# A change to a kernel

A Trainium2 kernel in raw Bass. Each change is traced through the code before it is run; then its result is given, and at the end why.

## The inputs

From the reference program:

~~~python
D_MODEL = 2048
BATCH = 1
SEQ = 256
DEPTH = 1
HEAD_DIM = 64
D_MIX = D_MODEL
N_MIX_HEADS = D_MIX // HEAD_DIM
N_CONV_GROUPS = N_MIX_HEADS // 4
N_FOX_HEADS = (N_MIX_HEADS - N_CONV_GROUPS) // 2
N_NSA_HEADS = N_MIX_HEADS - N_CONV_GROUPS - N_FOX_HEADS
NSA_GROUP = 4
N_NSA_KV = N_NSA_HEADS // NSA_GROUP
D_FOX = N_FOX_HEADS * HEAD_DIM
D_NSA = N_NSA_HEADS * HEAD_DIM
D_NSA_KV = N_NSA_KV * HEAD_DIM
D_CONV = N_CONV_GROUPS * HEAD_DIM
IN_SPLITS = (D_FOX, D_FOX, D_FOX, N_FOX_HEADS,
             D_NSA, D_NSA_KV, D_NSA_KV, D_NSA_KV, D_NSA_KV, D_NSA_KV, D_NSA_KV, 3 * N_NSA_HEADS,
             D_CONV, D_CONV)
D_IN = sum(IN_SPLITS)
D_FF = 4 * D_MODEL
Q_BLOCK = 128
CMP_LEN = 32
CMP_STRIDE = 16
SEL_LEN = 64
N_SEL = 16
WINDOW = 512
CONV_WIDTH = 31
N_BUCKETS = 32
MAX_DISTANCE = 128
EPS = 1e-6
NEG = -1e30
BIG = 1e9
kernel_name = "hybrid_fox_nsa_conformer_adaln_trunk"
_drawn_inputs = setup_inputs
def setup_inputs(seed: int = 0) -> dict:
    key = jax.random.key(seed)
    ks = jax.random.split(key, 24)
    n = jax.random.normal
    f32 = jnp.float32
    L, Dh = CMP_LEN, HEAD_DIM
    return {
        "x": n(ks[0], (BATCH, SEQ, D_MODEL), f32),
        "c": n(ks[1], (BATCH, D_MODEL), f32),
        "w_mod": n(ks[2], (DEPTH, D_MODEL, 6 * D_MODEL), f32) * (0.5 * D_MODEL ** -0.5),
        "b_mod": n(ks[3], (DEPTH, 6 * D_MODEL), f32) * 0.02,
        "norm1_g": 1.0 + 0.05 * n(ks[4], (DEPTH, D_MODEL), f32),
        "w_in": n(ks[5], (DEPTH, D_MODEL, D_IN), f32) * D_MODEL ** -0.5,
        "b_f": jax.random.uniform(ks[6], (DEPTH, N_FOX_HEADS), f32, 3.0, 6.0),
        "w_cmp_k": n(ks[7], (DEPTH, L, Dh, Dh), f32) * (L * Dh) ** -0.5,
        "w_cmp_v": n(ks[8], (DEPTH, L, Dh, Dh), f32) * (L * Dh) ** -0.5,
        "pos_cmp": n(ks[9], (DEPTH, L, Dh), f32) * 0.5,
        "conv_w": n(ks[10], (DEPTH, CONV_WIDTH, D_CONV), f32) * CONV_WIDTH ** -0.5,
        "conv_b": n(ks[11], (DEPTH, D_CONV), f32) * 0.02,
        "conv_ln_g": 1.0 + 0.05 * n(ks[12], (DEPTH, D_CONV), f32),
        "conv_ln_b": n(ks[13], (DEPTH, D_CONV), f32) * 0.02,
        "w_out": n(ks[14], (DEPTH, D_MIX, D_MODEL), f32) * D_MIX ** -0.5,
        "norm2_g": 1.0 + 0.05 * n(ks[15], (DEPTH, D_MODEL), f32),
        "w_mlp1": n(ks[16], (DEPTH, D_MODEL, D_FF), f32) * D_MODEL ** -0.5,
        "w_mlp2": n(ks[17], (DEPTH, D_FF, D_MODEL), f32) * D_FF ** -0.5,
        "rel_bias": n(ks[18], (N_BUCKETS, N_NSA_HEADS), f32) * 0.5,
        "final_g": 1.0 + 0.05 * n(ks[19], (D_MODEL,), f32),
    }
def setup_inputs(seed=0):
    import zlib
    import numpy as np
    out = dict(_drawn_inputs(seed))
    spreads = {}
    factors = {'norm1_g': 6.885,
     'b_f': 4.004,
     'conv_b': 29.718,
     'conv_ln_g': 24.863,
     'conv_ln_b': 62.929,
     'rel_bias': 2.702,
     'norm2_g': 4.973,
     'pos_cmp': 3.029}
    for name, (base, spread) in spreads.items():
        noise = np.random.default_rng([zlib.crc32(name.encode()), seed]).standard_normal(out[name].shape)
        drawn = base * np.exp(spread * noise) if base else spread * noise
        out[name] = __import__('jax').numpy.asarray(drawn.astype(out[name].dtype))
    for name, factor in factors.items():
        out[name] = (out[name] * factor).astype(out[name].dtype)
    return out
~~~

## The kernel

This version passes the check below. Parts that the changes do not touch are left out, as marked.

~~~python
import math
from contextlib import ExitStack
import numpy as np
import concourse.bass as bass
from concourse import mybir
P = 128
D = 2048
S = 256
TT = S // P
KT = D // P
FF = 4 * D
HD = 64
NFOX = 12
NNSA = 12
# ... lines 15 to 18 left out
CMP_LEN = 32
CONV_W = 31
CT = 4
D_CONV = CT * P
GW = 512
TAIL = 176
NB = 32
NEG = -1e30
SCALE = 8.0
EPS = 1e-6
QUARTERS = 4
HALVES = 8
N_IN = 11
# ... lines 32 to 35 left out
CA, CG, FV, FE, NQ, NS, NC, FA, FB, FC, TL = range(N_IN)
STRAIGHT = (FV, FE, TL)
OPEN_LONG = {FA: 3, FB: 0, FC: 1, TL: 2}
OPEN_LATE = {CA: 3, CG: 0, FV: 1, FE: 2}
UNITS = [(g, 0, 1, g % 4, True, g not in OPEN_LONG) for g in range(N_IN)]
# ... lines 41 to 44 left out
UNITS += [(g, 3, 1, i, True, True) for g, i in ((FA, 0), (FB, 1), (FC, 0))]
UNITS += [(g, 1, 3, i, True, True) for g, i in ((NQ, 1), (NS, 0), (NC, 1))]
UNITS += [(TL, 3, 1, 0, True, True)]
N_UNITS = len(UNITS)
COPIED = [u for u, (g, q, n, _, _, closed) in enumerate(UNITS) if closed and q + n < 4]
ADDED = [u for u, (g, q, n, _, _, closed) in enumerate(UNITS) if closed and q + n == 4]
BEFORE = [max((w for w in range(u) if UNITS[w][3] == UNITS[u][3]), default=None) for u in range(N_UNITS)]
IN_QUARTERS = [(g, q) for g, first, n, *_ in UNITS for q in range(first, first + n)]
N_IN_Q = len(IN_QUARTERS)
# ... lines 54 to 59 stand in the diff
G_OUT = N_IN
G_MLP = G_OUT + 4
N_GROUPS = G_MLP + 8 * QUARTERS
# ... lines 63 to 70 left out
FOX_STEPS = NFOX + 1
# ... lines 72 to 110 left out
def branch_of(a):
    return (a - NFOX) // 4 % 2
def head_of(a):
    return 4 * group_of(a) + a % 4
def pairs(step):
    first, count, t = (0, NFOX, step) if step < FOX_STEPS else (NFOX, 2 * NNSA, step - FOX_STEPS)
    if t % 2:
        return None, first + t - 1, None
    return first + t if t < count else None, None, first + t - 2 if t else None
MOD_FIRST = 8
# ... lines 121 to 127 stand in the diff
LATE_MODS = (4, 5, 6, 7, 9, 11, 12, 14, 15, 17, 18, 20)
assert MOD_FIRST + sum(MODS_AT.values()) == MOD_LATE
assert MOD_LATE + len(LATE_MODS) == MOD_G2
# ... lines 131 to 141 left out
def build(nc, x_d, c_d, crow_d, wmod_d, bcol_d, bmod_d, n1_d, n2_d, fg_d, main_d, tail_d, bf_d, wck_d, wcv_d, pos_d,
          convw_d, convb_d, lng_d, lnb_d, rel_d, onehot_d, out_d):
    f32, f32r = mybir.dt.float32, mybir.dt.float32r
    ALU, ACT, AX = mybir.AluOpType, mybir.ActivationFunctionType, mybir.AxisListType
    bias_scratch = nc.dram_tensor("bias_scratch", (NNSA, BPAD), f32, kind="Internal").ap()
    ctx = ExitStack()
    with ctx:
        def sb(name, shape, dt=f32, where=ctx):
            return where.enter_context(nc.sbuf_tensor(name, shape, dt))
        def sem(name):
            return ctx.enter_context(nc.semaphore(name))
        raw = [sb(f"raw{i}", [P, 4 * GW]) for i in range(4)]
        w_hi = [sb(f"w_hi{i}", [P, 2 * GW], f32r) for i in range(4)]
        w_lo = [sb(f"w_lo{i}", [P, 2 * GW], f32r) for i in range(4)]
        mod_raw = [sb(f"mod_raw{i}", [P, D]) for i in range(2)]
# ... lines 157 to 166 left out
        b_col = sb("b_col", [P, 4 * KT])
        seen = sb("seen", [P, 1])
        c_col = sb("c_col", [P, KT])
        c_tmp = sb("c_tmp", [P, KT])
        c_act = sb("c_act", [P, KT])
        n1 = sb("n1", [P, KT])
        n2 = sb("n2", [P, KT])
        scale_h = sb("scale_h", [P, KT])
        ssq = sb("ssq", [P, 3, TT, 4])
        mean_sq = sb("mean_sq", [P, TT])
        root = sb("root", [P, TT])
        rstd = sb("rstd", [P, TT])
        newton = sb("newton", [P, TT])
        bf_b = sb("bf_b", [P, NFOX])
        convw = sb("convw", [P, CT, CONV_W])
        convb = sb("convb", [P, CT])
        table = sb("table", [P, 3])
        lng = sb("lng", [P, CT])
        lnb = sb("lnb", [P, CT])
        pos_t = sb("pos_t", [P, CMP_LEN])
        rel_t = sb("rel_t", [NB, NNSA])
# ... lines 188 to 202 left out
        K = 1024
# ... lines 204 to 213 left out
        x_a = at("x_a", 0, [P, TT, D])
        sq_a = at("sq_a", 16 * K, [P, D])
        onehot = at("onehot", 24 * K, [NB, S])
# ... lines 217 to 248 left out
        y = at("y", 48 * K, [P, TT, D])
        y_out = [raw[i] for i in range(4)]
        p_cmp_t = z_t[:, 21:24, :]
        var_b, root_b, inv_b, newton_b = (conv_in[:, i, 0:S] for i in range(4))
        quad = [ctx.enter_context(nc.psum_tensor(f"quad{i}", [P, 4 * GW], f32)) for i in range(2)]
        pair = [quad[i // 2][:, i % 2 * 2 * GW:(i % 2 + 1) * 2 * GW] for i in range(4)]
# ... lines 255 to 262 stand in the diff
        hi_done = sem("hi_done")
        lo_done = sem("lo_done")
        pe_half = sem("pe_half")
# ... lines 266 to 269 left out
        mod_step = sem("mod_step")
# ... lines 271 to 274 left out
        act_sq = sem("act_sq")
        act_root = sem("act_root")
        dve_ms = sem("dve_ms")
        rstd_ok = sem("rstd_ok")
        xn_ok = sem("xn_ok")
# ... lines 280 to 282 left out
        xt_ok = sem("xt_ok")
# ... lines 284 to 341 left out
        y_ok = sem("y_ok")
        y_ok_act = sem("y_ok_act")
        y_out_s = sem("y_out_s")
# ... lines 345 to 350 stand in the diff
                return [(conv_in[:, :, CONV_W - 1:], by_feature)]
            if g == CG:
                return [(conv_y[:, :, :], by_feature)]
# ... lines 354 to 366 left out
        def final_part(i):
            return i // 2, slice(i % 2 * (D // 2), (i % 2 + 1) * (D // 2))
        block = ctx.enter_context(nc.Block())
        @block.sync
        def _(sp):
# ... lines 372 to 408 stand in the diff
                        modulation(m, m % 2)
                        m += 1
                if turn == X2_TURN:
                    sp.wait_ge(mt_ps, 6)
                    for tt in range(TT):
                        sp.dma_start(x2[:, tt, :], x_d[tt * P:(tt + 1) * P, :]).then_inc(x2_in, 16)
# ... lines 415 to 429 left out
            sp.wait_ge(evac_dve, 4)
            sp.dma_start(acc[1][:, :], fg_d.to_broadcast([P, D])).then_inc(fg_in, 16)
            with sp.Fori(1, QUARTERS) as q:
                mlp_loads(q)
            for i in range(4):
                tt, half = i // 2, i % 2
                sp.wait_ge(y_ok_act if i % 2 else y_ok, i // 2 + 1)
                sp.dma_start(out_d[tt * P:(tt + 1) * P, half * D // 2:(half + 1) * D // 2],
                             y_out[i][:, 0:D // 2]).then_inc(y_out_s, 16)
            sp.wait_ge(y_out_s, 4 * 16)
        @block.gpsimd
        def _(pool):
# ... lines 442 to 466 left out
            for s in range(2):
                a = acc[1 - s]
                pool.wait_ge(mod_step, (1, MOD_G2 + 1)[s])
                nc.gpsimd.memset(a[:, :], 0.0).then_inc(acc_zero, 1)
                pool.wait_ge(acc_zero, s + 1)
                pool.dma_start(a[0:1, :], bmod_d[s:s + 1, :]).then_inc(acc_init[s], 16)
# ... lines 473 to 517 stand in the diff
                    A(h_f[b % 2][:, (k % 2) * S:(k % 2 + 1) * S], xn_t[:, k, :], ACT.Identity,
                      bias=m_sum[:, 2 * k:2 * k + 1], scale=scale_h[:, k:k + 1]).then_inc(h_ok, 1)
                act.wait_ge(h_ok, 2 * b + 2)
                A(act_hi[:, 2 * b:2 * b + 2, :], h_f[b % 2][:, :].rearrange("p (k t) -> p k t", k=2), ACT.Copy)\
                    .then_inc(h_hi, 1)
            def bias_rows():
                act.wait_ge(consts, 1)
                act.wait_ge(bias_ps, 1)
                A(bias_p[:, P - 1:P - 1 + S], aux[3][0:NNSA, 0:S], ACT.Copy, scale=SCALE).then_inc(bias_row, 1)
# ... lines 527 to 533 stand in the diff
            def conv_products(tap):
                if tap in SCALAR_TAPS:
                    i = SCALAR_TAPS.index(tap)
                    act.wait_ge(conv_sem, SCALAR_TAPS[i - 2] + 1 if i > 2 else 1)
                    for ct in range(CT):
                        dst = conv_y[:, ct, :] if tap == 0 else conv_p[i % 2][:, ct, :]
# ... lines 540 to 548 stand in the diff
                    last = A(score[a % 2][:, at:at + n], score[a % 2][:, at:at + n], ACT.Exp, scale=-1.0,
                             bias=neg_max[:, 2 * a + tt:2 * a + tt + 1],
                             accum_out=row_sum[:, 2 * a + tt:2 * a + tt + 1])
                last.then_inc(p_ready, 1)
            def copy_transposes(a):
# ... lines 554 to 556 left out
                A(prob_t[a % 2][:, :], head_bank[a % 2][:, 0:3 * P], ACT.Copy).then_inc(t_act, 1)
            def mix_hi(n):
                act.wait_ge(mt_ps, n + 1)
                dst = fox_hi[:, 2 * n:2 * n + 2, :] if n < 3 else nsa_hi[:, 2 * n - 6:2 * n - 4, :]
                A(dst, spare[:, :].rearrange("p (k t) -> p k t", k=2), ACT.Copy).then_inc(mt_hi, 1)
            def gate_piece(cg):
                act.wait_ge(pe_mod, cg + 1)
                A(acc[1][:, cg * GW:(cg + 1) * GW], spare[:, :], ACT.Copy).then_inc(gate_row, 1)
            def squares(n, cg, sums, junk):
                act.wait_ge(x2_sum, sums)
                for tt in range(TT):
                    A(junk[tt][:, cg * GW:(cg + 1) * GW], x2[:, tt, cg * GW:(cg + 1) * GW], ACT.Square,
# ... lines 569 to 580 stand in the diff
                if turn == TAP_HALF - 1:
                    act.wait_ge(evac_add, added(CG))
                    A(conv_y[:, :, :], conv_y[:, :, :], ACT.Sigmoid).then_inc(conv_sig, 1)
                if turn in H_AT:
                    scale_shift(H_AT[turn])
                if half is not None:
                    weight_hi_in(half)
                if step is not None:
# ... lines 589 to 596 left out
                if turn in EARLY_TURNS:
                    i = 2 + EARLY_TURNS.index(turn)
                    act.wait_ge(pe_half, EARLY_END[i])
                    A(early[i - 2][:, :], pair[EARLY_PAIR[i]][:, :], ACT.Copy).then_inc(early_ok, 1)
                if turn == LF_TURN + 1:
                    act.wait_ge(evac_add, added(FE))
                    A(gate[:, :, :], val_n[:, :, COL_G:COL_G + 3 * NNSA], ACT.Sigmoid).then_inc(gate_ok, 1)
                    act.wait_ge(lf_in, 1)
                    A(lf[1][:, :, :], lf[1][:, :, :], ACT.Exp, scale=-1.0).then_inc(lf_exp, 1)
                if turn in MIX_TURNS:
                    mix_hi(MIX_TURNS.index(turn))
                if turn == NSA_TURN - PRE_ITEMS:
                    act.wait_ge(pe_half, IN_HALVES)
# ... lines 610 to 615 left out
                    A(k_swap[HD:P, :, :], z_t[0:HD, 18:21, :], ACT.Copy).then_inc(swap_ok, 1)
                    A(k_swap[0:HD, :, :], z_t[HD:P, 18:21, :], ACT.Copy).then_inc(swap_ok, 1)
                if turn == NSA_TURN:
                    act.wait_ge(ln_var, 1)
                    A(root_b, var_b, ACT.Sqrt).then_inc(ln_root, 1)
                if turn == NSA_TURN + 4:
                    act.wait_ge(ln_y, 1)
                    A(conv_in[:, :, 0:S], conv_y[:, :, :], ACT.Sigmoid).then_inc(ln_sig, 1)
                if turn == NSA_TURN + 6:
                    act.wait_ge(conv_fin, 1)
                    for b in range(2):
                        A(conv_hi[:, 2 * b:2 * b + 2, :], conv_y[:, 2 * b:2 * b + 2, :], ACT.Copy).then_inc(mc_hi, 1)
                if turn == NSA_TURN + 7:
                    act.wait_ge(cmp_x, 3)
                    A(p_cmp[:, :, :, 0:16], s_cmp[:, :, :, :], ACT.Exp, scale=1.0 / SCALE).then_inc(cmp_exp, 1)
# ... lines 631 to 639 left out
            act.wait_ge(dve_ms, 2)
            A(root[:, :], mean_sq[:, :], ACT.Sqrt).then_inc(act_root, 1)
            act.wait_ge(rstd_ok, 2)
            for n in range(2):
                cols = slice(n * (D // 2), (n + 1) * (D // 2))
                A(xn2[:, 1, cols], x2[:, 1, cols], ACT.Copy, scale=rstd[:, 1:2]).then_inc(xn_act, 1)
            act.wait_ge(col_ok, KT // 2 + 1)
            def scale_shift2(b, source):
                if b >= 2:
                    act.wait_ge(h2_ready, b - 1)
                for k in (2 * b, 2 * b + 1):
                    A(h2_f[b % 2][:, (k % 2) * S:(k % 2 + 1) * S], source[:, (k % 2) * S:(k % 2 + 1) * S],
                      ACT.Identity, bias=m_sum[:, 2 * KT + 2 * k:2 * KT + 2 * k + 1],
                      scale=scale_h[:, k:k + 1]).then_inc(h_ok, 1)
            def normalized(b):
# ... lines 655 to 657 left out
                else:
                    A(late_tile(b), aux[b % 2][:, :], ACT.Copy).then_inc(late_ok, 1)
            def first_relu(i):
                if i:
                    act.wait_ge(u_ready, i)
                A(relu[:, :], pair[UP_PAIR[i]][:, :], ACT.Relu).then_inc(up_used, 1)
            def copy_rest(q, i):
                act.wait_ge(u_ready, q * 4 + i)
                banks = quad[i % 2][:, :].rearrange("p (m h t) -> p m h t", m=4, h=2)
                A(relu[:, :].rearrange("p (k t) -> p k t", k=4), banks[:, :, 1, :], ACT.Copy).then_inc(up_copy, 1)
# ... lines 668 to 685 left out
            def mlp_quarter(q, final=False):
                for i in range(8):
                    g = q * 8 + (G_MLP + i)
                    for j in range(HALVES):
                        if j == 4 and 1 <= i <= 4:
                            act.wait_ge(pe_half, g * 8)
# ... lines 692 to 708 left out
            act.wait_ge(dve_ms, 3)
            A(root[:, :], mean_sq[:, :], ACT.Sqrt).then_inc(act_root, 1)
            act.wait_ge(rstd_ok, 3)
            act.wait_ge(y_gain, 4)
            for i in (1, 3):
                tt, cols = final_part(i)
                A(y_out[i][:, 0:D // 2], y[:, tt, cols], ACT.Copy, scale=rstd[:, tt:tt + 1]).then_inc(y_ok_act, 1)
        @block.tensor
        def _(pe):
            mm = nc.tensor.matmul
            def feature_rows(par, j, k, kk, begin, end):
                for m in range(4):
                    out = pair[par][:, m * S:(m + 1) * S]
                    cols = slice(kk * GW + m * P, kk * GW + (m + 1) * P)
# ... lines 723 to 727 left out
            def merged_rows(par, j, k, kk, begin, end):
                for m in range(4):
                    out = quad[par][:, m * GW:(m + 1) * GW]
                    cols = slice(kk * GW + m * P, kk * GW + (m + 1) * P)
# ... lines 732 to 736 left out
            def token_rows(par, j, k, kk, a_hi, a_lo, begin, end, width=GW):
                for tt in range(TT):
                    out = pair[par][:, tt * GW:tt * GW + width]
                    cols = slice(kk * width, (kk + 1) * width)
# ... lines 741 to 746 left out
            def up_group(g, par):
                for j in range(HALVES):
                    pe.wait_ge(lo_done, g * 8 + (j + 1))
# ... lines 750 to 752 left out
                    last.then_inc(pe_half, 1)
            def down_group(q, cg, gates=False):
                g = q * 8 + (G_MLP + 4 + cg)
                for j in range(HALVES):
                    if gates and j == 6:
                        pe.wait_ge(up_used, 4 * QUARTERS)
                        pe.wait_ge(mod_step, 6 * KT + 1)
                        rows(0, [aux[n][:, :] for n in range(4)])
                    pe.wait_ge(u_ready, q * 4 + (j // 2 + 1))
                    pe.wait_ge(lo_done, g * 8 + (j + 1))
# ... lines 763 to 765 left out
                    last.then_inc(pe_half, 1)
            def half_in(n):
# ... lines 768 to 775 left out
                pe.wait_ge(lo_done, n + 1)
                for kk in range(2):
# ... lines 778 to 780 left out
                    if g in STRAIGHT:
                        last = token_rows(at, n, k, kk, act_hi, act_lo, begin, end, TAIL if g == TL else GW)
                    else:
                        last = feature_rows(at, n, k, kk, begin, end)
                last.then_inc(pe_half, 1)
            def rows(a, banks):
                for cg in range(4):
# ... lines 788 to 795 stand in the diff
                    for tt in range(TT):
                        k = 2 * b + kk
# ... lines 798 to 803 stand in the diff
                if i >= 2 and j == 0:
                    pe.wait_ge(evac_add, added((NC, TL)[i - 2]))
                elif i < 2 and j == 0:
                    pe.wait_ge(early_ok, i + 1)
                elif i == 2 and j == 6:
                    pe.wait_ge(t_act, NFOX + 2 * NNSA)
                elif i == 3 and j == 6:
# ... lines 811 to 816 left out
                pe.wait_ge(lo_done, n + 1)
# ... lines 818 to 822 left out
                last.then_inc(pe_half, 1)
# ... lines 824 to 830 left out
            def scores(first):
# ... lines 832 to 835 left out
                else:
                    pe.wait_ge(t_act, first)
# ... lines 838 to 884 left out
            def mix_transposes(n):
                if n < 3:
                    pe.wait_ge(o_used, n + 1)
                    source = mix_f[:, :, 4 * n * HD:4 * (n + 1) * HD]
                else:
                    pe.wait_ge(mix_done, n - 2)
                    source = mix_n[:, :, 4 * (n - 3) * HD:4 * (n - 2) * HD]
# ... lines 892 to 912 left out
            def gate_rows(cg):
                pe.wait_ge(mod_step, MOD_H2 + 1)
                mm(spare[:, :], ones[:, :], acc[1][:, cg * GW:(cg + 1) * GW], start=True, stop=True)\
                    .then_inc(pe_mod, 1)
            for slot, (half, step) in enumerate(SLOTS):
                if step is not None:
                    scored, transposed, summed = pairs(step)
                    if summed is not None:
                        outputs(summed)
                        outputs(summed + 1)
                    if scored is not None:
                        scores(scored)
                    if transposed is not None:
# ... lines 926 to 936 stand in the diff
                if slot == MIX_SLOTS[0]:
                    pe.wait_ge(f_sb, 1)
                    mix_transposes(0)
                if slot == MIX_SLOTS[1]:
                    pe.wait_ge(mix_ready, 1)
                    mix_transposes(1)
                if slot == MIX_SLOTS[2]:
# ... lines 944 to 1007 left out
                if slot == MIX_SLOTS[5]:
                    pe.wait_ge(mix_mul, 6)
                    mix_transposes(5)
                if half is not None:
                    if half < IN_HALVES:
                        half_in(half)
                    else:
# ... lines 1015 to 1021 stand in the diff
                elif b >= KT // 4 + 2:
                    pe.wait_ge(late_ok, b - 1 - KT // 4)
                for kk in range(2):
# ... lines 1025 to 1029 left out
            def first_up():
                normalized(0)
                for n, (i, j) in enumerate(FIRST_UP):
# ... lines 1033 to 1039 left out
                    pe.wait_ge(lo_done, G_MLP * 8 + n + 1)
# ... lines 1041 to 1043 left out
                    last.then_inc(pe_half, 1)
# ... lines 1045 to 1066 left out
        def _(dve):
            v = nc.vector
            TS, TTn, STT = v.tensor_scalar, v.tensor_tensor, v.scalar_tensor_tensor
            chain = [0]
            def link(ins):
                ins.then_inc(dve_c, 1)
                chain[0] += 1
                dve.wait_ge(dve_c, chain[0])
            def weight_lo(g, j, width=GW):
                dve.wait_ge(hi_done, g * 8 + (j + 1))
                TTn(w_lo[j % 4][:, 0:2 * width], block_half(raw, j, width),
                    w_hi[j % 4][:, 0:2 * width].bitcast(f32), ALU.subtract).then_inc(lo_done, 1)
            def modulation_column(m, src, full, arrivals):
                dve.wait_ge(full, arrivals)
                col = m if m < MOD_G1 else m - KT
                v.tensor_tensor_reduce(out=src[:, :], in0=src[:, :], in1=acc[0][:, :], scale=1.0, scalar=0.0,
                                       op0=ALU.mult, op1=ALU.add, accum_out=m_col[:, col:col + 1])\
                    .then_inc(mod_step, 1)
            def modulation_row(m, k, gate, src, full, arrivals, first=False):
                dve.wait_ge(full, arrivals)
                if first:
                    dve.wait_ge(acc_init[gate], 16)
                dve.wait_ge(mod_step, m + 1)
                out = acc[1 - gate][:, :]
# ... lines 1091 to 1097 stand in the diff
                    modulation_column(m, *source)
            def scale_shift(first, count, done, gain, at):
                dve.wait_ge(mod_step, done + 1)
                cols = slice(2 * first, 2 * (first + count))
                link(TTn(m_sum[:, cols], m_col[:, cols], b_col[:, cols], ALU.add))
# ... lines 1103 to 1111 stand in the diff
                link(TTn(newton[:, :], newton[:, :], mean_sq[:, :], ALU.mult))
                link(TS(newton[:, :], newton[:, :], -0.5, 1.5, ALU.mult, ALU.add))
                TTn(rstd[:, :], rstd[:, :], newton[:, :], ALU.mult).then_inc(rstd_ok, 1)
            dve.wait_ge(c_sig, 1)
            TTn(c_act[:, :], c_tmp[:, :], c_col[:, :], ALU.mult)
            TTn(acc[0][:, :], acc[1][:, :], acc[0][:, :], ALU.mult).then_inc(mod_step, 1)
            dve.wait_ge(mod_step, 1)
            def split_h(b):
                dve.wait_ge(h_hi, b + 1)
                src = h_f[b % 2][:, :].rearrange("p (k t) -> p k t", k=2)
# ... lines 1122 to 1134 stand in the diff
                v.tensor_copy(act_hi[:, 2 * b:2 * b + 2, :], src).then_inc(h_hi, 1)
                dve.wait_ge(h_hi, KT // 2 + b + 1)
                TTn(act_lo[:, 2 * b:2 * b + 2, :], src, act_hi[:, 2 * b:2 * b + 2, :].bitcast(f32),
                    ALU.subtract).then_inc(h2_ready, 1)
            def add_tap(tap):
# ... lines 1140 to 1143 left out
                elif tap in VECTOR_TAPS:
                    dve.wait_ge(conv_sem, tap)
                    for ct in range(CT):
                        last = STT(conv_y[:, ct, :], conv_in[:, ct, tap:tap + S], convw[:, ct, tap:tap + 1],
                                   conv_y[:, ct, :], ALU.mult, ALU.add)
                    last.then_inc(conv_sem, 1)
                elif tap > 0:
                    n = SCALAR_TAPS.index(tap)
                    dve.wait_ge(conv_tap, n + 1)
# ... lines 1153 to 1159 stand in the diff
                last.then_inc(evac_add, 1)
            def bias_of(h, tt):
                n = (tt + 1) * P
# ... lines 1163 to 1178 left out
            def outputs(unit):
# ... lines 1180 to 1195 left out
                else:
# ... lines 1197 to 1199 left out
                    if group_of(a):
                        TTn(out, out, t, ALU.add).then_inc(mix_done, 1)
# ... lines 1202 to 1204 left out
            def compress_inputs(n):
                dve.wait_ge(evac_add, added(NC))
                dve.wait_ge(pe_half, IN_HALVES)
                dst, tokens, blocks = ((0, 0, 16), (1, 16, 15))[n]
                for odd in range(2):
                    src = z_t[odd * HD:(odd + 1) * HD, 21:24, :]
# ... lines 1211 to 1229 left out
            def mix_lo(n):
                dve.wait_ge(mt_hi, n + 1)
                hi, lo, k = (fox_hi, fox_lo, 2 * n) if n < 3 else (nsa_hi, nsa_lo, 2 * n - 6)
                TTn(lo[:, k:k + 2, :], spare[:, :].rearrange("p (k t) -> p k t", k=2),
                    hi[:, k:k + 2, :].bitcast(f32), ALU.subtract).then_inc(mix_ready, 1)
            upd3 = upd[:, :].rearrange("p (t n) -> p t n", t=TT)
            bank3 = [pair[i][:, :].rearrange("p (t n) -> p t n", t=TT) for i in range(4)]
            def out_residual(i):
                dve.wait_ge(pe_half, OUT_END[i])
# ... lines 1239 to 1241 left out
                cols = slice(i * GW, (i + 1) * GW)
                gated(bank3[OUT_PAIR[i]], acc[1], cols, i)
                dve.wait_ge(evac_dve, i + 1)
                TTn(x2[:, :, cols], x2[:, :, cols], upd3, ALU.add).then_inc(x2_sum, 1)
            def early3(i):
                return early[i - 2][:, :].rearrange("p (t n) -> p t n", t=TT)
            def early_gated(i):
                dve.wait_ge(early_ok, i - 1)
                dve.wait_ge(gate_row, 4)
                cols = slice(i * GW, (i + 1) * GW)
                link(TTn(early3(i), early3(i), view(acc[1][:, cols], [[0, TT], [1, GW]]), ALU.mult))
            def early_residual(i):
                cols = slice(i * GW, (i + 1) * GW)
                link(TTn(x2[:, :, cols], x2[:, :, cols], early3(i), ALU.add))
            def gated(bank3, row, cols, done):
                gate3 = view(row[:, cols], [[0, TT], [1, GW]])
                if done:
                    dve.wait_ge(x2_sum, done)
# ... lines 1260 to 1267 stand in the diff
                if step is not None:
                    scored, _, summed = pairs(step)
                    if scored is not None:
                        bias_scores(scored)
                        bias_scores(scored + 1)
# ... lines 1273 to 1279 stand in the diff
                if half is not None:
                    weight_lo_in(half)
                if 0 < turn - TAP_HALF - 1 < CONV_W:
                    add_tap(turn - TAP_HALF - 1)
                if turn - 1 in H_AT:
                    split_h(H_AT[turn - 1])
                if turn == LF_TURN:
                    dve.wait_ge(small_in, 16 * N_SMALL)
# ... lines 1288 to 1290 left out
                if turn == LF_TURN + 2:
# ... lines 1292 to 1302 left out
                    STT(log_f[:, :, :], s, -2.0, lf[0][:, :, :], ALU.mult, ALU.add).then_inc(lf_ok, 1)
# ... lines 1304 to 1324 left out
                if turn == NSA_TURN:
                    dve.wait_ge(ln_ps, 2)
                    TS(var_b, spare[:, S:2 * S], EPS, None, ALU.add).then_inc(ln_var, 1)
# ... lines 1328 to 1415 left out
            dve.wait_ge(rstd_ok, 2)
            for n in range(2):
                cols = slice(n * (D // 2), (n + 1) * (D // 2))
                TS(xn2[:, 0, cols], x2[:, 0, cols], rstd[:, 0:1], None, ALU.mult).then_inc(xn_ok, 1)
            def first_square(i):
# ... lines 1421 to 1427 left out
                TTn(u_lo[:, tiles, :], r3, u_hi[:, tiles, :].bitcast(f32), ALU.subtract).then_inc(u_ready, 1)
            def up_sum(q, i):
# ... lines 1430 to 1432 left out
                TTn(r3, r3, banks[:, :, 0, :], ALU.add).then_inc(up_used, 1)
                dve.wait_ge(up_used, q * 4 + (i + 1))
                STT(relu[:, :], relu[:, :], 0.0, relu[:, :], ALU.max, ALU.mult).then_inc(up_square, 1)
            def up_rest(q, i):
                tiles = slice(4 * i, 4 * i + 4)
                dve.wait_ge(u_cast, q * 4 + (i - 3))
                TTn(u_lo[:, tiles, :], relu[:, :].rearrange("p (k t) -> p k t", k=4),
                    u_hi[:, tiles, :].bitcast(f32), ALU.subtract).then_inc(u_ready, 1)
            def down_sum(q, cg, first=False):
                cols = slice(cg * GW, (cg + 1) * GW)
                dve.wait_ge(pe_half, q * 64 + 8 * (G_MLP + 4 + cg + 1))
                if first:
                    v.tensor_copy(y[:, :, cols], bank3[cg]).then_inc(evac_dve, 1)
                else:
                    dve.wait_ge(evac_dve, q * 4 + (cg + 1))
                    TTn(y[:, :, cols], y[:, :, cols], bank3[cg], ALU.add).then_inc(evac_dve, 1)
            def gate_y():
                dve.wait_ge(gate_row, 8)
                dve.wait_ge(evac_dve, 4 + 4 * (QUARTERS - 1))
                for cg in range(4):
                    cols = slice(cg * GW, (cg + 1) * GW)
                    link(TTn(y[:, :, cols], y[:, :, cols], view(acc[0][:, cols], [[0, TT], [1, GW]]), ALU.mult))
                    TTn(x2[:, :, cols], x2[:, :, cols], y[:, :, cols], ALU.add).then_inc(x2_sum, 1)
                    yield
            def down_last(cg):
                cols = slice(cg * GW, (cg + 1) * GW)
                done = 4 * QUARTERS + cg + 1
                dve.wait_ge(pe_half, 8 * (N_GROUPS - 4 + cg + 1))
                gated(bank3[cg], acc[0], cols, 8 + cg)
                dve.wait_ge(evac_dve, done)
                TTn(x2[:, :, cols], x2[:, :, cols], upd3, ALU.add).then_inc(x2_sum, 1)
# ... lines 1464 to 1466 left out
            def mlp_quarter(q, final=False):
                gating = gate_y()
                for i in range(8):
                    for j in range(HALVES):
# ... lines 1471 to 1474 left out
                        if j == 4 and i == 0:
                            down_sum(q - 1, 3, isinstance(q, int) and q == 1)
# ... lines 1477 to 1481 left out
                            next(gating)
                        weight_lo(q * 8 + (G_MLP + i), j)
                        if i < 4 and j == 3:
# ... lines 1485 to 1491 stand in the diff
                if n == 5:
                    split_h2(3)
                if n - 1 in LATE_H:
# ... lines 1495 to 1498 left out
                if n % 8 == 4 and n // 8 >= 5:
                    down_sum(0, n // 8 - 5, first=True)
# ... lines 1501 to 1516 left out
            dve.wait_ge(rstd_ok, 3)
            dve.wait_ge(y_gain, 4)
            for i in (0, 2):
                tt, cols = final_part(i)
                TS(y_out[i][:, 0:D // 2], y[:, tt, cols], rstd[:, tt:tt + 1], None, ALU.mult).then_inc(y_ok, 1)
# ... lines 1522 to 1602 left out
~~~

## The check

Each version is built for the chip and then run in the instruction-level simulator with its race detector on. The run must end, and the outputs must be finite and agree with the reference within bounds. A version can fail by a data race, a semaphore race, a deadlock, NaN or inf, wrong values, a read of memory that it has not written, or a refusal by the build. The simulator fills memory that was never written with NaN and refuses most reads of bytes that still belong to an earlier tile.

## Change 1, to the kernel above

~~~diff
--- before.py
+++ after.py
@@ -54,6 +54,10 @@
 FIRST_HALF = [2 * sum(unit[2] for unit in UNITS[:u]) for u in range(N_UNITS + 1)]
 HALF_AT = [(u, j) for u, unit in enumerate(UNITS) for j in range(2 * unit[2])]
 IN_HALVES = 2 * N_IN_Q
+HALF_AT[0:8] = [(n % 4, n // 4) for n in range(8)]
+UNIT_END = [5 + u if u < 4 else FIRST_HALF[u + 1] for u in range(N_UNITS)]
+FIRST_MODS = 4
+RAW_LOADS = (2, 2, 3, 3)
 assert N_IN_Q == 4 * N_IN
 def added(g):
     return 1 + [UNITS[u][0] for u in ADDED].index(g)
@@ -121,7 +125,7 @@
 MOD_G1 = 2 * KT
 MOD_H2 = 3 * KT
 MOD_G2 = 5 * KT
-MODS_AT = {2 * q + 1: 1 + (q in (3, 8)) for q in range(30) if q != 14}
+MODS_AT = {4: 1, 6: 1} | {2 * q + 1: 1 + (q in (3, 8)) for q in range(2, 30) if q != 14}
 MODS_AT |= {FOX_AT + AHEAD + t: 1 for t in range(1, 13)}
 MODS_AT |= {NSA_TURN + t: 1 for t in (0, 1, 2, 3, 4, 5, 6, 7, 9, 11, 12, 14, 16, 18, 20, 22, 24)}
 MOD_LATE = 68
@@ -255,8 +259,9 @@
         aux = [pair[2 + i // 2][:, i % 2 * GW:(i % 2 + 1) * GW] for i in range(4)]
         head_bank, o_bank, spare = aux[0:2], aux[2], aux[3]
         c_in = sem("c_in")
+        col_in = sem("col_in")
         small_in = sem("small_in")
-        x_in = sem("x_in")
+        x_in = [sem(f"x_in{i}") for i in range(TT)]
         consts = sem("consts")
         raw_full = [sem(f"raw_full{i}") for i in range(4)]
         mod_full = [sem(f"mod_full{i}") for i in range(2)]
@@ -345,6 +350,8 @@
         N_SMALL = 10
         def block_half(tensor, j, width):
             return tensor[(j // 2) % 4][:, (j % 2) * 2 * width:(j % 2 + 1) * 2 * width]
+        def first_half(n):
+            return raw[n % 4][:, n // 4 * 2 * GW:(n // 4 + 1) * 2 * GW]
         def results_of(g, bank):
             by_feature = bank[:, :].rearrange("p (k t) -> p k t", k=4)
             if g == CA:
@@ -372,37 +379,57 @@
             def weights(g, q):
                 sp.wait_ge(lo_done, (g - 1) * 8 + 2 * q + 2)
                 sp.dma_start(raw[q][:, :], main_d[g * 4 + q, :, :]).then_inc(raw_full[q], 16)
-            def weights_in(n):
-                sp.wait_ge(mod_step, MOD_FIRST - 4 + n + 2)
-                sp.dma_start(raw[n][:, :], main_d[n, :, :]).then_inc(raw_full[n], 16)
+            def first_part(n):
+                if n in (2, 3):
+                    sp.wait_ge(mod_step, n + 2)
+                sp.dma_start(first_half(n), main_d[n % 4, :, n // 4 * 2 * GW:(n // 4 + 1) * 2 * GW])\
+                    .then_inc(raw_full[n % 4], 16)
             def modulation(m, slot):
-                if not (isinstance(m, int) and m < MOD_FIRST + 2):
-                    sp.wait_ge(mod_step, m)
+                sp.wait_ge(mod_step, m - 2 if isinstance(m, int) and m < 6 else m)
                 sp.dma_start(mod_raw[slot][:, :], wmod_d[m, :, :]).then_inc(mod_full[slot], 16)
+            sp.dma_start(c_col[:, :], c_d).then_inc(c_in, 16)
             sp.dma_start(acc[0][:, :], crow_d.to_broadcast([P, D])).then_inc(c_in, 16)
-            sp.dma_start(c_col[:, :], c_d).then_inc(c_in, 16)
-            sp.dma_start(n1[:, :], n1_d).then_inc(c_in, 16)
-            sp.dma_start(b_col[:, :], bcol_d).then_inc(c_in, 16)
+            for m in range(2):
+                sp.dma_start(mod_raw[m][:, :], wmod_d[m, :, :]).then_inc(mod_full[m], 16)
             for tt in range(TT):
-                sp.dma_start(x_a[:, tt, :], x_d[tt * P:(tt + 1) * P, :]).then_inc(x_in, 16)
-            for m in range(MOD_FIRST):
-                if m >= 4:
-                    sp.wait_ge(mod_step, m - 4 + 2)
-                sp.dma_start(raw[m % 4][:, :], wmod_d[m, :, :]).then_inc(raw_full[m % 4], 16)
+                sp.dma_start(x_a[:, tt, :], x_d[tt * P:(tt + 1) * P, :]).then_inc(x_in[tt], 16)
+            sp.dma_start(n1[:, :], n1_d).then_inc(col_in, 16)
+            sp.dma_start(b_col[:, :], bcol_d).then_inc(col_in, 16)
+            for m in range(2, 4):
+                sp.dma_start(raw[m][:, :], wmod_d[m, :, :]).then_inc(raw_full[m], 16)
+            first_part(0)
+            first_part(1)
+            loads = [(n2[:, :], n2_d),
+                     (rel_t[:, :], rel_d), (onehot[:, :], onehot_d),
+                     (bf_b[:, :], bf_d.to_broadcast([P, NFOX])), (convw[:, :, :], convw_d),
+                     (convb[:, :], convb_d), (lng[:, :], lng_d), (lnb[:, :], lnb_d),
+                     (pos_t[0:HD, :], pos_d), (pos_t[HD:P, :], pos_d)]
+            assert len(loads) == N_SMALL
+            for dst, src in loads:
+                sp.dma_start(dst, src).then_inc(small_in, 16)
+            modulation(4, 0)
+            first_part(2)
+            modulation(5, 1)
+            first_part(3)
+            modulation(6, 0)
+            first_part(4)
+            modulation(7, 1)
+            for n in range(5, 8):
+                first_part(n)
+            for n in range(2):
+                modulation(MOD_FIRST + n, n)
             def next_quarter(r):
-                sp.wait_ge(lo_done, 2 * (r - 4) + 2)
+                sp.wait_ge(lo_done, r + 1 if r < 8 else 2 * (r - 4) + 2)
                 g, q = IN_QUARTERS[r] if r < N_IN_Q else (None, None)
                 if g == TL:
                     sp.dma_start(raw[r % 4][:, 0:4 * TAIL], tail_d[q, :, :]).then_inc(raw_full[r % 4], 16)
                 else:
                     sp.dma_start(raw[r % 4][:, :], main_d[r, :, :]).then_inc(raw_full[r % 4], 16)
-            for n in range(4):
-                weights_in(n)
-                if n < 2:
-                    modulation(MOD_FIRST + n, n)
             m = MOD_FIRST + 2
             for turn, (half, _) in enumerate(TURNS):
-                if half is not None and half % 2:
+                if half is not None and 4 <= half < 8:
+                    next_quarter(half)
+                elif half is not None and half >= 8 and half % 2:
                     next_quarter(half // 2 + 4)
                 for _ in range(MODS_AT.get(turn, 0)):
                     if m < MOD_G2:
@@ -473,45 +500,45 @@
         @block.scalar
         def _(act):
             A = nc.scalar.activation
-            act.wait_ge(c_in, 4 * 16)
+            act.wait_ge(c_in, 2 * 16)
             A(c_tmp[:, :], c_col[:, :], ACT.Sigmoid)
             A(acc[1][:, :], acc[0][:, :], ACT.Sigmoid).then_inc(c_sig, 1)
-            loads = [(n2[:, :], n2_d),
-                     (rel_t[:, :], rel_d), (onehot[:, :], onehot_d),
-                     (bf_b[:, :], bf_d.to_broadcast([P, NFOX])), (convw[:, :, :], convw_d),
-                     (convb[:, :], convb_d), (lng[:, :], lng_d), (lnb[:, :], lnb_d),
-                     (pos_t[0:HD, :], pos_d), (pos_t[HD:P, :], pos_d)]
-            for dst, src in loads:
-                act.dma_start(dst, src).then_inc(small_in, 16)
-            assert len(loads) == N_SMALL
             def sqrt_table(n):
                 act.wait_ge(c_sig, 1)
                 A(table[:, n:n + 1], c_tmp[:, 0:1], ACT.Sqrt)
             sqrt_table(0)
-            act.wait_ge(x_in, 16 * TT)
-            for n in range(4 * TT):
-                tt, cg = n % TT, n // TT
-                A(sq_a[:, n * GW // 2:(n + 1) * GW // 2].bitcast(mybir.dt.bfloat16),
-                  x_a[:, tt, cg * GW:(cg + 1) * GW], ACT.Square, accum_out=ssq[:, 0, tt, cg:cg + 1])\
-                    .then_inc(act_sq, 1)
+            for tt in range(TT):
+                act.wait_ge(x_in[tt], 16)
+                A(sq_a[:, tt * (D // 2):(tt + 1) * (D // 2)].bitcast(mybir.dt.bfloat16), x_a[:, tt, :], ACT.Square,
+                  accum_out=ssq[:, 0, tt, 0:1]).then_inc(act_sq, 1)
             act.wait_ge(dve_ms, 1)
             A(root[:, :], mean_sq[:, :], ACT.Sqrt).then_inc(act_root, 1)
-            act.wait_ge(rstd_ok, 1)
-            for tt in range(TT):
-                A(x_a[:, tt, :], x_a[:, tt, :], ACT.Copy, scale=rstd[:, tt:tt + 1]).then_inc(xn_ok, 1)
-            for b in range(KT // 2):
+            def scale_x(half):
+                act.wait_ge(rstd_ok, 1)
+                cols = slice(half * (D // 2), (half + 1) * (D // 2))
+                for tt in range(TT):
+                    A(x_a[:, tt, cols], x_a[:, tt, cols], ACT.Copy, scale=rstd[:, tt:tt + 1]).then_inc(xn_ok, 1)
+            def copy_x(b):
                 act.wait_ge(xt_ps, b + 1)
                 A(xn_t[:, 2 * b:2 * b + 2, :], aux[b % 2][:, :].rearrange("p (k t) -> p k t", k=2),
                   ACT.Copy).then_inc(xt_ok, 1)
+            def first_hi(n):
+                act.wait_ge(raw_full[n], 16 * (RAW_LOADS[n] - 1))
+                A(w_hi[n][:, :], first_half(n), ACT.Copy).then_inc(hi_done, 1)
             def weight_hi(g, j, width=GW):
-                act.wait_ge(raw_full[j // 2], (g + (1 + MOD_FIRST // 4)) * 16)
-                if not (isinstance(g, int) and g == 0 and j < 4):
-                    act.wait_ge(pe_half, g * 8 + j - 3)
+                act.wait_ge(raw_full[j // 2], (g + RAW_LOADS[j // 2]) * 16)
+                act.wait_ge(pe_half, g * 8 + j - 3)
                 A(w_hi[j % 4][:, 0:2 * width], block_half(raw, j, width), ACT.Copy).then_inc(hi_done, 1)
             def weight_hi_in(n):
-                weight_hi(n // 8, n % 8, TAIL if n < IN_HALVES and UNITS[HALF_AT[n][0]][0] == TL else GW)
+                if n < 8:
+                    act.wait_ge(raw_full[n % 4], 16 * RAW_LOADS[n % 4])
+                    act.wait_ge(pe_half, n - 3)
+                    A(w_hi[n % 4][:, :], first_half(n), ACT.Copy).then_inc(hi_done, 1)
+                else:
+                    weight_hi(n // 8, n % 8, TAIL if n < IN_HALVES and UNITS[HALF_AT[n][0]][0] == TL else GW)
             def scale_shift(b):
                 act.wait_ge(col_ok, b + 1)
+                act.wait_ge(xt_ok, b + 1)
                 if b >= 2:
                     act.wait_ge(h_ready, b - 1)
                 for k in (2 * b, 2 * b + 1):
@@ -527,7 +554,7 @@
                 act.wait_ge(bias_row, 1)
                 act.dma_start(bias_scratch[:, :], bias_p[:, :]).then_inc(bias_out, 16)
             def copy_result(u):
-                act.wait_ge(pe_half, FIRST_HALF[u + 1])
+                act.wait_ge(pe_half, UNIT_END[u])
                 for dst, src in results_of(UNITS[u][0], pair[UNITS[u][3]]):
                     last = A(dst, src, ACT.Copy)
                 last.then_inc(evac_act, 1)
@@ -540,9 +567,21 @@
                         last = A(dst, conv_in[:, ct, tap:tap + S], ACT.Copy if tap else ACT.Identity,
                                  scale=convw[:, ct, tap:tap + 1], bias=0.0 if tap else convb[:, ct:ct + 1])
                     last.then_inc(conv_tap, 1)
-            for b in range(2):
-                scale_shift(b)
-                weight_hi_in(b)
+            scale_x(0)
+            copy_x(0)
+            copy_x(1)
+            first_hi(0)
+            scale_shift(0)
+            first_hi(1)
+            copy_x(2)
+            copy_x(3)
+            first_hi(2)
+            scale_x(1)
+            first_hi(3)
+            for b in range(4, 8):
+                copy_x(b)
+            bias_rows()
+            scale_shift(1)
             def exp_scores(a):
                 act.wait_ge(s_biased, a + 1)
                 for tt, (at, n) in enumerate(((0, P), (P, S))):
@@ -569,12 +608,10 @@
                       accum_out=ssq[:, n, tt, cg:cg + 1]).then_inc(act_sq, 1)
             junk = [xn2[:, tt, :] for tt in range(TT)]
             for turn, (half, step) in enumerate(TURNS):
-                if turn < 2:
+                if turn < FIRST_MODS:
                     continue
-                if turn == 5:
-                    bias_rows()
                 for u in COPIED:
-                    if turn == FIRST_HALF[u + 1] + 3:
+                    if turn == UNIT_END[u] + 3:
                         if u == COPIED[0]:
                             act.wait_ge(bias_out, 16)
                         copy_result(u)
@@ -788,8 +825,8 @@
                     last = mm(banks[cg], ones[:, :], acc[a][:, cg * GW:(cg + 1) * GW], start=True, stop=True)
                 last.then_inc(pe_mod, 1)
             pe.wait_ge(consts, 1)
-            pe.wait_ge(xn_ok, TT)
-            for b in range(KT // 2):
+            def x_transposes(b):
+                pe.wait_ge(xn_ok, 2 if b < 4 else 4)
                 if b >= 2:
                     pe.wait_ge(xt_ok, b - 1)
                 for kk in range(2):
@@ -798,6 +835,8 @@
                         last = nc.tensor.transpose(aux[b % 2][:, kk * S + tt * P:kk * S + (tt + 1) * P],
                                                    x_a[:, tt, k * P:(k + 1) * P], ident[:, :])
                 last.then_inc(xt_ps, 1)
+            for b in range(4):
+                x_transposes(b)
             def half_out(n):
                 i, j = OUT_ITEMS[n - IN_HALVES]
                 at = EARLY_PAIR[i] if i >= 2 and j < 3 else OUT_PAIR[i]
@@ -926,11 +965,12 @@
                         transposes(transposed)
                         transposes(transposed + 1)
                 if slot == 2:
+                    for b in range(4, 8):
+                        x_transposes(b)
                     pe.wait_ge(small_in, 16 * N_SMALL)
                     mm(spare[0:NNSA, 0:S], rel_t[:, :], onehot[:, :], start=True, stop=True).then_inc(bias_ps, 1)
-                if slot == FIRST_HALF[2]:
                     pe.wait_ge(xt_ok, KT // 2)
-                if slot == FIRST_HALF[3]:
+                if slot == 3:
                     pe.wait_ge(bias_row, 1)
                 if slot == F_SLOT:
                     forget_sums()
@@ -1015,7 +1055,7 @@
                         half_out(half)
             def normalized(b):
                 half = 1 if b < KT // 4 else 2
-                pe.wait_ge(xn_ok, TT + half)
+                pe.wait_ge(xn_ok, 2 * TT + half)
                 pe.wait_ge(xn_act, half)
                 if 2 <= b < KT // 4 + 2:
                     pe.wait_ge(h_ok, 2 * (KT // 2 + b - 1))
@@ -1091,7 +1131,7 @@
                 STT(out, src[:, :], c_act[:, bass.ds(k, 1)], out, ALU.mult, ALU.add).then_inc(mod_step, 1)
             def later_modulation(m):
                 n = m - MOD_FIRST
-                source = (mod_raw[n % 2], mod_full[n % 2], 16 * (n // 2 + 1))
+                source = (mod_raw[n % 2], mod_full[n % 2], 16 * (n // 2 + 4))
                 if MOD_G1 <= m < MOD_H2:
                     modulation_row(m, m - MOD_G1, 0, *source, first=m == MOD_G1)
                 else:
@@ -1103,9 +1143,11 @@
                 STT(scale_h[:, at:at + count], view(m_sum[:, cols], [[2, count]], 1), 1.0, gain[:, at:at + count],
                     ALU.add, ALU.mult).then_inc(col_ok, 1)
             def inverse_rms(n):
-                dve.wait_ge(act_sq, 4 * TT * (n + 1))
-                link(v.tensor_reduce(newton[:, :], ssq[:, n, :, :], AX.X, ALU.add))
-                TS(mean_sq[:, :], newton[:, :], 1.0 / D, EPS, ALU.mult, ALU.add).then_inc(dve_ms, 1)
+                dve.wait_ge(act_sq, TT + 4 * TT * n)
+                total = ssq[:, 0, :, 0] if n == 0 else newton[:, :]
+                if n:
+                    link(v.tensor_reduce(newton[:, :], ssq[:, n, :, :], AX.X, ALU.add))
+                TS(mean_sq[:, :], total, 1.0 / D, EPS, ALU.mult, ALU.add).then_inc(dve_ms, 1)
                 dve.wait_ge(act_root, n + 1)
                 link(v.reciprocal(rstd[:, :], root[:, :]))
                 link(TTn(newton[:, :], rstd[:, :], rstd[:, :], ALU.mult))
@@ -1122,13 +1164,30 @@
                 TTn(act_lo[:, 2 * b:2 * b + 2, :], src, act_hi[:, 2 * b:2 * b + 2, :].bitcast(f32),
                     ALU.subtract).then_inc(h_ready, 1)
             def weight_lo_in(n):
-                weight_lo(n // 8, n % 8, TAIL if n < IN_HALVES and UNITS[HALF_AT[n][0]][0] == TL else GW)
-            for m in range(MOD_FIRST):
-                if m == 2:
-                    inverse_rms(0)
-                modulation_column(m, raw[m % 4], raw_full[m % 4], 16 * (m // 4 + 1))
-                if m % 4 == 3:
-                    scale_shift(m // 2 - 1, 2, m + 1, n1, m // 2 - 1)
+                if n < 8:
+                    dve.wait_ge(hi_done, n + 1)
+                    TTn(w_lo[n % 4][:, :], first_half(n), w_hi[n % 4][:, :].bitcast(f32), ALU.subtract)\
+                        .then_inc(lo_done, 1)
+                else:
+                    weight_lo(n // 8, n % 8, TAIL if n < IN_HALVES and UNITS[HALF_AT[n][0]][0] == TL else GW)
+            modulation_column(0, mod_raw[0], mod_full[0], 16)
+            modulation_column(1, mod_raw[1], mod_full[1], 16)
+            inverse_rms(0)
+            modulation_column(2, raw[2], raw_full[2], 16)
+            modulation_column(3, raw[3], raw_full[3], 16)
+            dve.wait_ge(col_in, 2 * 16)
+            scale_shift(0, 2, 4, n1, 0)
+            weight_lo_in(0)
+            split_h(0)
+            weight_lo_in(1)
+            modulation_column(4, mod_raw[0], mod_full[0], 32)
+            weight_lo_in(2)
+            modulation_column(5, mod_raw[1], mod_full[1], 32)
+            weight_lo_in(3)
+            modulation_column(6, mod_raw[0], mod_full[0], 48)
+            modulation_column(7, mod_raw[1], mod_full[1], 48)
+            scale_shift(2, 2, 8, n1, 2)
+            split_h(1)
             def split_h2(b):
                 dve.wait_ge(h_ok, KT + 2 * b + 2)
                 src = h2_f[b % 2][:, :].rearrange("p (k t) -> p k t", k=2)
@@ -1153,7 +1212,7 @@
                     dve.wait_ge(conv_sem, tap)
                     TTn(conv_y[:, :, :], conv_y[:, :, :], conv_p[n % 2][:, :, :], ALU.add).then_inc(conv_sem, 1)
             def add_result(u):
-                dve.wait_ge(pe_half, FIRST_HALF[u + 1])
+                dve.wait_ge(pe_half, UNIT_END[u])
                 dve.wait_ge(evac_act, 1 + [UNITS[c][0] for c in COPIED].index(UNITS[u][0]))
                 for dst, src in results_of(UNITS[u][0], pair[UNITS[u][3]]):
                     last = TTn(dst, dst, src, ALU.add)
@@ -1260,8 +1319,8 @@
                 TTn(upd3, bank3, gate3, ALU.mult).then_inc(evac_dve, 1)
             m = MOD_FIRST
             for turn, (half, step) in enumerate(TURNS):
-                if turn < 2:
-                    split_h(turn)
+                if turn < FIRST_MODS:
+                    continue
                 if turn == 8:
                     dve.wait_ge(bias_out, 16)
                     link(v.memset(conv_in[:, :, 0:CONV_W - 1], 0.0))
@@ -1273,7 +1332,7 @@
                     if summed is not None and summed % 4 == 2:
                         outputs(summed // 4)
                 for u in ADDED:
-                    if turn == FIRST_HALF[u + 1] + 3:
+                    if turn == UNIT_END[u] + 3:
                         add_result(u)
                 if turn == TAP_HALF:
                     add_tap(-1)
@@ -1485,7 +1544,7 @@
                             gate2_row(q, i)
             def gate2_row(q, i, first=False):
                 modulation_row(q * 4 + (5 * KT + i), q * 4 + i, 1, mod_raw[i % 2], mod_full[i % 2],
-                               q * 32 + 16 * ((5 * KT - MOD_FIRST + i) // 2 + 1), first)
+                               q * 32 + 16 * ((5 * KT - MOD_FIRST + i) // 2 + 4), first)
             for b in range(3):
                 split_h2(b)
             for n in range(4, 8 * HALVES):
~~~

### Trace

1. The hunks, in order.
 - Constants: `HALF_AT[0:8]` becomes unit n%4, j n//4; `UNIT_END`, `FIRST_MODS`, `RAW_LOADS` are new.
 - `MODS_AT`: entries 1 and 3 move to 4 and 6.
 - Semaphores: `col_in` is new and `x_in` is split by tile.
 - `first_half` is a new view of `raw`.
 - SP prologue: first modulations in `mod_raw` and `raw[2..3]`, weight halves by `first_part`, small loads moved from ACT; `next_quarter` waits change.
 - ACT prologue: whole-row squares, `scale_x`, `copy_x`, `first_hi`, new order.
 - ACT loop: starts at turn 4; `copy_result` uses `UNIT_END`.
 - PE: `x_transposes` split 4 and 4 around slots 0 and 1; slot 3 waits `bias_row`; `normalized` count.
 - DVE: `mod_full` offset 4, `act_sq` counts, new prologue, `UNIT_END`, `gate2_row` offset.

2. Half order. Halves 0 to 3 are j 0 of units 0 to 3, halves 4 to 7 are j 1. Unit u ends at half 4+u, so the count is 5+u, equal to `UNIT_END`. Units 0 to 3 use pairs 0 to 3. The `h_ready` wait in `half_in` is in left-out lines; only its use by tile pair (k 0,1 for j 0) is assumed.

3. PSUM. `aux[0:2]` is pair 2 and `spare` is the second half of pair 3. Do halves 2 and 3 overwrite unread transposes? Slot 2 runs `x_transposes(4..7)`, the bias matmul, then `pe.wait_ge(xt_ok, KT // 2)`, before half 2 enters pair 2. Slot 3 has `pe.wait_ge(bias_row, 1)` before half 3 enters pair 3. Halves 0 and 1 use pairs 0 and 1. Closed.

4. Scaled x. `scale_x(0)` gives `xn_ok` 2 and covers columns 0 to 1023, that is k 0 to 7, b 0 to 3. `x_transposes(4)` waits 4. `normalized` then expects 2*TT+half, which is 4 plus the later increments. Squares: each of two activations takes 2048 elements into 1024 fp32 words viewed as bf16, also 2048. `act_sq` is 2, then 10, 18; `TT + 4 * TT * n` gives the same. `ssq[:, 0, :, 0]` has both tiles written. Closed.

5. Is there a wait cycle in the prologue? ACT runs `scale_x(0)`, copies 0 and 1, `first_hi(0)`, `scale_shift(0)`, which needs `col_ok` 1. DVE gives that after modulations 0 to 3, loaded without a wait on ACT's later work. PE half 0 needs `lo_done` 1 and tile pair 0, both from DVE. ACT reaches `bias_rows` after copies 4 to 7, which need `xn_ok` 4 from its own earlier `scale_x(1)`. PE reaches the bias matmul after halves 0 and 1, needing `lo_done` 2. `scale_shift(1)` needs `col_ok` 2, from modulations 4 to 7. No cycle is seen in the printed lines.

6. Small columns. `c_in` is waited at 32 for two loads, `col_in` at 32 for two before `scale_shift(0, 2, 4, n1, 0)` reads `b_col` and `n1`. `small_in` still counts ten. Each wait is for the full total of its loads, so no partial count can mislead. Closed.

7. `mod_full`. Slot 0 loads 0, 4, 6, 8: counts 16, 32, 48, 64; `16 * (0 // 2 + 4)` is 64. Slot 1 loads 1, 5, 7, 9 likewise. Loads 4 and 5 wait `m - 2`, 2 and 3, which is modulation 0 and 1 done, because `mod_step` starts at 1 and modulation m makes it m+2. Loads 6 and 7 wait `m`, which is modulation 4 and 5 done. Each load starts after the prior wait on its slot was met. Closed.

8. `raw_full`, totals. `raw[0]`: parts 0 and 4 bring 16 and 32, then group 1 waits (1+2)*16 = 48. `raw[3]`: modulation 3 brings 16, part 3 brings 32, part 7 brings 48, group 1 waits (1+3)*16 = 64. The totals agree.

9. `raw_full`, overlap in flight. The Trainium skill's DMA page says that a DMA's engines finish independently, that completion is not FIFO per issuing engine, and that two DMAs in flight on one semaphore let one wait pass on the other's increments. So each part n+4 must be issued after the wait for part n was met. The loads and the waits on SP are:
 - `modulation(6, 0)`: waits `mod_step` 6, then `first_part(4)`.
 - `modulation(7, 1)`: waits `mod_step` 7, then `first_part(5)`, `first_part(6)`, `first_part(7)` with no further wait, since `if n in (2, 3)` excludes them.

10. Parts 4, 5, 6. `mod_step` 6 means modulation 4 ended. On DVE it follows `weight_lo_in(0)` and `weight_lo_in(1)`, which wait `hi_done` 1 and 2. Those come from `first_hi(0)` and `first_hi(1)`, after their waits of 16 on `raw_full[0]` and `[1]`. Parts 4 and 5 are therefore ordered. `mod_step` 7 means modulation 5 ended, which follows `weight_lo_in(2)`, so `first_hi(2)` had met `raw_full[2]` at 32. Part 6 is ordered.

11. Part 7. DVE's order is `weight_lo_in(2)`, `modulation_column(5, ...)`, `weight_lo_in(3)`, `modulation_column(6, ...)`. `mod_step` 7 is reached before `weight_lo_in(3)`. ACT's `first_hi(3)` comes after `first_hi(2)` and `scale_x(1)`, and nothing makes `mod_step` 7 wait for it. `first_hi(3)` is the first consumer of part 3: `act.wait_ge(raw_full[n], 16 * (RAW_LOADS[n] - 1))`, 32 on `raw_full[3]`. Does another line prove part 3 landed before SP issues part 7? SP waits only on `mod_step` there, and modulations 0 to 5 read `mod_raw` and `raw[2..3]` up to count 16. None waits for part 3. So from count 16, increments of part 3 and of part 7 can both fill the count to 32. `first_hi(3)` may then read columns 0 to 1023 of `raw[3]` before they have all landed. The printed lines do not close this.

12. Data overlap of the two parts: part 3 writes columns 0 to 1023, part 7 writes 1024 to 2047, so the writes themselves are disjoint. Modulation 3's in-place write to `raw[3]` is complete at `mod_step` 5, which part 3 waits for. The fault is in the count alone.

13. Remaining places. `next_quarter(4)` waits `lo_done` 5, after halves 0 and 4, the two users of `raw[0]`; quarter 7 waits 8 likewise, so those reloads are ordered. `w_hi[0]` is rewritten for half 4 after `pe_half` 1. `MODS_AT` keeps its sum, so the assertion holds. `h_f` and `xn_t` addresses against `x_a` are in left-out lines, and `scale_shift(0)` now writes `h_f` before the second transposes; no guess is made.

14. Weighing. The counts, PSUM reuse and wait order hold. The one open fault is part 7 sharing `raw_full[3]` with a part 3 that nothing shows to be finished, against a wait of 32 that either can meet. It is structural, in the first microseconds, and ahead of any possible consequence in the values. The expected first report is a semaphore race on `raw_full[3]`. The remaining doubt is whether the detector credits order within one queue.

Verdict before the run: it fails with a semaphore race (chance of passing: 27 in 100).

### Result

The version failed with a semaphore race.

~~~text
SemaphoreRace: SP (I-139) increments semaphore 109:raw_full3 from 32 to 48 and is not ordered after Activation (I-972)'s wait for it >= 32, which can be met by SP (I-131) (incremented it to 32) and also by this update: on hardware the wait may pass after either.
~~~

## Trying a fix

Step 11 already found this fault. `raw_full3` is `raw_full[3]`; Activation's wait for 32 is the one in `first_hi(3)`, SP (I-131) is `first_part(3)`, and SP (I-139), 32 to 48, is `first_part(7)`. Part 7 needs a wait showing that `first_hi(3)` has passed; `hi_done` 4 shows it directly.

~~~diff
--- before.py
+++ after.py
@@ -383,4 +383,6 @@
                 if n in (2, 3):
                     sp.wait_ge(mod_step, n + 2)
+                elif n == 7:
+                    sp.wait_ge(hi_done, 4)
                 sp.dma_start(first_half(n), main_d[n % 4, :, n // 4 * 2 * GW:(n // 4 + 1) * 2 * GW])\
                     .then_inc(raw_full[n % 4], 16)
~~~

`hi_done` reaches 4 only after `first_hi(3)` has met its wait for 32, so part 7's increment is ordered after it. No cycle is visible: modulations 4 to 7 and parts 0 to 6 are issued earlier, and ACT needs nothing later from SP to reach `first_hi(3)`. Parts 4 to 6 and quarters 4 to 7 are already ordered. The remaining risk is a second fault in left-out lines, likely an address overlap of `h_f` with `x_a` or a wait in `half_in`. Chance of passing: 77 in 100.

The patched version passed the check.

The pass confirms that `sp.wait_ge(hi_done, 4)` closes the reported race and that neither a deadlock nor a second fault lay behind it in the simulator; the patched version was not run on a chip. It cures the fault. "Needs" above was too strict: a wait on SP for 32 on `raw_full[3]` before part 7 would also order part 7's increment after the increments that `first_hi(3)` counts. The patch gives up only the overlap of part 7 with ACT's work up to `first_hi(3)`: modulation 8, next on SP, waits `mod_step` 8, which already follows `weight_lo_in(3)`. No other printed place needs the mend.

## Why change 1 failed

An increment that a wait did not count is safe when it is ordered after that wait or after the increments the wait counted; part 7's was ordered after neither. The Trainium skill's DMA page gives the ground: a DMA's engines finish independently, so issue order on SP does not put part 7's increments after all of part 3's.

Before the change, one `weights_in(3)` load filled the quarter after modulation 7, and the next load waited `lo_done` 8.

The result on a chip could be wrong (not run): increments of parts 3 and 7 together can fill the count while part 3 is incomplete, so `first_hi(3)` could read bytes that modulation 3 left in `raw[3]` in place of weights.

The trace in hindsight. The verdict before the run was right, and step 11 decided it. Step 9's "must be issued after the wait for part n was met" is stricter than the rule, since order after the increments that the wait counted is enough; step 11 asked for that too and found neither. Step 10's clearing of parts 4, 5 and 6 holds: the patched version adds no wait for them and passed. The result settles step 14's doubt for this case: the detector does not credit issue order on SP's queue as ordering the increments of parts 3 and 7 on `raw_full[3]`. Steps 2 and 5 rested on left-out lines of `half_in` for the tile-pair wait, and step 13 left the `h_f` and `xn_t` addresses open; the patched version's pass covers them in the simulator.

To carry over. When loads share one semaphore, check for each later load that its increment is ordered after each wait that does not count it, or after the increments which that wait counts. Check every index, since here parts 4 to 6 were covered by the order of `weight_lo_in` calls and part 7 was not.
